# A change to a kernel

A Trainium2 kernel in raw Bass. Each change is traced through the code before it is run; then its result is given, and at the end why.

## The inputs

From the reference program:

~~~python
D_MODEL = 1024
BATCH = 1
SEQ = 256
DEPTH = 1
DEC_BATCH = 8
DEC_SEQ = 4
PAST_LEN = 2048
PAGE_SIZE = 128
H_A = 4
DK_A = 128
DV_A = 128
D_A = H_A * DK_A
DV_TOT_A = H_A * DV_A
HGRN_CHUNK = 64
H_B = 8
HD_B = 64
D_B = H_B * HD_B
LORA_W = 64
LORA_A = 64
LORA_G = 128
RW_START = 2 * D_A + 2 * DV_TOT_A
RW_COLS = 3 * D_B + LORA_W + LORA_A + LORA_G
GATE_START = RW_START + RW_COLS
D_IN = GATE_START + 2 * D_MODEL
N_EXPERTS = 32
TOP_K = 4
D_FF = 1024
SWIGLU_LIMIT = 7.0
SWIGLU_ALPHA = 1.702
MOE_BLOCK = 128
EPS = 1e-6
RWKV_GN_EPS = 64e-5
kernel_name = "hgrn2_rwkv7_gated_moe_decode_step"
_drawn_inputs = setup_inputs
def setup_inputs(seed: int = 0) -> dict:
    key = jax.random.key(seed)
    ks = jax.random.split(key, 32)
    def nrm(k, shape, scale):
        return jax.random.normal(k, shape, jnp.float32) * scale
    return {
        "x_prompt": nrm(ks[0], (BATCH, SEQ, D_MODEL), 1.0),
        "x_sample": nrm(ks[1], (DEC_BATCH, DEC_SEQ, D_MODEL), 1.0),
        "state_hgrn": nrm(ks[2], (DEPTH, DEC_BATCH, H_A, DK_A, DV_A), 0.5),
        "state_rwkv": nrm(ks[3], (DEPTH, DEC_BATCH, H_B, HD_B, HD_B), 0.3),
        "state_shift": nrm(ks[4], (DEPTH, DEC_BATCH, D_MODEL), 1.0),
        "norm1_w": 1.0 + nrm(ks[5], (DEPTH, D_MODEL), 0.02),
        "w_in": nrm(ks[6], (DEPTH, D_MODEL, D_IN), D_MODEL ** -0.5),
        "hgrn_lb_logits": nrm(ks[7], (DEPTH + 1, D_A), 0.5),
        "hgrn_gnorm_w": 1.0 + nrm(ks[8], (DEPTH, DV_A), 0.02),
        "rwkv_mu": jax.random.uniform(ks[9], (DEPTH, RW_COLS), jnp.float32),
        "rwkv_w0": nrm(ks[10], (DEPTH, D_B), 0.5),
        "rwkv_w2": nrm(ks[11], (DEPTH, LORA_W, D_B), 0.5 * LORA_W ** -0.5),
        "rwkv_a0": nrm(ks[12], (DEPTH, D_B), 0.1),
        "rwkv_a2": nrm(ks[13], (DEPTH, LORA_A, D_B), 0.5 * LORA_A ** -0.5),
        "rwkv_g2": nrm(ks[14], (DEPTH, LORA_G, D_B), LORA_G ** -0.5),
        "rwkv_k_k": 0.85 + nrm(ks[15], (DEPTH, D_B), 0.02),
        "rwkv_k_a": 1.0 + nrm(ks[16], (DEPTH, D_B), 0.02),
        "rwkv_r_k": nrm(ks[17], (DEPTH, H_B, HD_B), 0.1),
        "rwkv_ln_w": 1.0 + nrm(ks[18], (DEPTH, D_B), 0.02),
        "rwkv_ln_b": nrm(ks[19], (DEPTH, D_B), 0.02),
        "w_branch_a": nrm(ks[20], (DEPTH, DV_TOT_A, D_MODEL), DV_TOT_A ** -0.5),
        "w_branch_b": nrm(ks[21], (DEPTH, D_B, D_MODEL), D_B ** -0.5),
        "w_out": nrm(ks[22], (DEPTH, D_MODEL, D_MODEL), D_MODEL ** -0.5),
        "norm2_w": 1.0 + nrm(ks[23], (DEPTH, D_MODEL), 0.02),
        "router_w": nrm(ks[24], (DEPTH, D_MODEL, N_EXPERTS), D_MODEL ** -0.5),
        "router_b": nrm(ks[25], (DEPTH, N_EXPERTS), 0.01),
        "expert_w_gu": nrm(ks[26], (DEPTH, N_EXPERTS, D_MODEL, 2 * D_FF), D_MODEL ** -0.5),
        "expert_b_gu": nrm(ks[27], (DEPTH, N_EXPERTS, 2 * D_FF), 0.01),
        "expert_w_down": nrm(ks[28], (DEPTH, N_EXPERTS, D_FF, D_MODEL), D_FF ** -0.5),
        "expert_b_down": nrm(ks[29], (DEPTH, N_EXPERTS, D_MODEL), 0.01),
        "final_norm_w": 1.0 + nrm(ks[30], (D_MODEL,), 0.02),
    }
def setup_inputs(seed=0):
    import zlib
    import numpy as np
    out = dict(_drawn_inputs(seed))
    spreads = {}
    factors = {'rwkv_k_k': 3.53, 'expert_b_gu': 8.0, 'expert_b_down': 8.0, 'final_norm_w': 2.764}
    for name, (base, spread) in spreads.items():
        noise = np.random.default_rng([zlib.crc32(name.encode()), seed]).standard_normal(out[name].shape)
        drawn = base * np.exp(spread * noise) if base else spread * noise
        out[name] = __import__('jax').numpy.asarray(drawn.astype(out[name].dtype))
    for name, factor in factors.items():
        out[name] = (out[name] * factor).astype(out[name].dtype)
    return out
~~~

## The kernel

This version passes the check below. Parts that the changes do not touch are left out, as marked.

~~~python
from contextlib import ExitStack
import concourse.bass as bass
from concourse import mybir
P = 128
F32 = mybir.dt.float32
I32 = mybir.dt.int32
BF16 = mybir.dt.bfloat16
U32 = mybir.dt.uint32
ALU = mybir.AluOpType
ACT = mybir.ActivationFunctionType
AX = mybir.AxisListType
D = 1024
KT = D // P
NP_, NS = 256, 32
NB, TS = 8, 4
NT = NP_ + NS
NX = NT + NB
TILES = [(0, 128), (128, 128), (256, 32)]
HA, DA = 4, 128
HB, DB = 8, 64
DR = HB * DB
C = 32
NC_P = NP_ // C
FM = 4 * NT
NE, TOPK = 32, 4
DFF = 1024
EPS = 1e-6
GN_EPS = 64e-5
LIMIT, ALPHA = 7.0, 1.702
W_SCALE = -0.6065306597126334
SLOTS = 64
OVER = (NT * TOPK) // (SLOTS + 1)
BLOCKS = NE + OVER
TABS = BLOCKS + 2
TW = 7
RING, CH = 12, 2048
RING_MIX = 4
CPC = 256
N_IN = 23
MIX_CHUNKS = N_IN + 4 + 4
ECH = 12
def bcast(ap, shape):
    return ap.to_broadcast(shape)
def layer_kernel(nc, x_prompt, x_sample, state_hgrn, state_rwkv, state_shift, norm1_w, w_in, hgrn_lb_logits,
# ... lines 45 to 49 left out
    with ctx:
        def sb(name, cols, dt=F32, rows=P):
            return ctx.enter_context(nc.sbuf_tensor(name, [rows, cols], dt))
        def sem(name):
            return ctx.enter_context(nc.semaphore(name))
# ... lines 55 to 57 left out
        def take(n):
            a = arena[:, at[0]:at[0] + n]
            at[0] += n
            return a
        ident = take(128)
# ... lines 63 to 66 left out
        before = take(128)
# ... lines 68 to 96 left out
        PL, HR, ZR = scratch[:, 0:5952], scratch[:, 5952:11072], scratch[:, 11072:16384]
# ... lines 98 to 104 left out
        par_rows = scratch[:, 11072 + 3 * D:11072 + 3 * D + 128]
# ... lines 106 to 121 left out
        bank = [ctx.enter_context(nc.psum_tensor(f"bank{i}", [P, 512], F32)) for i in range(8)]
        late = sb("late", 136)
        lt = [0]
        def ltake(n):
            a = late[:, lt[0]:lt[0] + n]
            lt[0] += n
            return a
# ... lines 129 to 133 left out
        ramp = ones64
        ramp_i = fm[11].bitcast(I32)[:, 0:2 * SLOTS]
        rw_sb = fm[9][:, 512:512 + KT * NE]
        tab = fm[11][:, 720:720 + TABS * TW]
        st2 = ltake(96)
        st3 = ltake(24)
        gselc, selc = ltake(2 * TW)[:, :], st3[:, 15:18]
# ... lines 141 to 149 left out
        def rtake(n):
            a = arena[:, rt[0]:rt[0] + n]
            rt[0] += n
            return a
        lg, v8, i8f, gk = rtake(96), rtake(24), rtake(24), rtake(12)
        gsum, Mk, M, Rk = rtake(6), rtake(384), rtake(96), rtake(96)
        dst_e, off_e, dest, Ck = rtake(96), rtake(NE), rtake(12), rtake(NE)
        nov, ovend, ramp64, btf = rtake(NE), rtake(NE), rtake(64), rtake(64)
        wte, pmod = rtake(96), rtake(1)
        qk, inb, sk = (rtake(3 * TABS * TOPK) for _ in range(3))
        le = qk[:, 0:(TABS - NE) * NE]
        wT = fm[1][0:NE, 0:NT]
        bt = ctx.enter_context(nc.sbuf_tensor("block_table", [1, 64], I32))
        nblk = ctx.enter_context(nc.sbuf_tensor("block_count", [1, 2], I32))
        i8 = ctx.enter_context(nc.sbuf_tensor("expert_index", [P, 24], U32))
        braw = arena[:, off_lora:off_lora + 2 * DFF]
        bdn = arena[0:NE, off_lnw:off_lnw + D]
        bgu3 = fm[6][:, 0:DFF].bitcast(BF16)
# ... lines 168 to 172 left out
        sel, gsel = fm[11][:, 0:3 * SLOTS], fm[11][:, 256:256 + 6 * SLOTS]
        ind = fm[11][:, 640:704].bitcast(BF16)
        smp_dram = nc.dram_tensor("smp_dram", [HB, NB, TS, 6, DB], F32, kind="Internal").ap()
        ysm_dram = nc.dram_tensor("ysm_dram", [2, HB, NB, TS, 32], F32, kind="Internal").ap()
        names = {}
        def S(name):
            if name not in names:
                names[name] = sem(name)
            return names[name]
        counts = {}
        def done(ins, name):
            ins.then_inc(S(name), 1)
            counts[name] = counts.get(name, 0) + 1
            return counts[name]
        def done_wait(eng, ins, name):
            eng.wait_ge(S(name), done(ins, name))
# ... lines 189 to 195 left out
        def mix_chunk(n):
            s = n % RING_MIX if n < N_IN + 6 else n - (N_IN + 6) + RING_MIX
            slot = ring[:, s * CH:(s + 1) * CH]
            if n < N_IN:
                return slot.rearrange("p (k c) -> p k c", k=KT), v_in[:, :, starts[n]:starts[n] + CPC]
            n -= N_IN
            src, k0 = [(ba, 0), (ba, 2), (bb, 0), (bb, 2), (wo, 0), (wo, 2), (wo, 4), (wo, 6)][n]
            return slot.rearrange("p (k c) -> p k c", k=2), src[:, k0:k0 + 2, :]
        v_gu = expert_w_gu[0].rearrange("e (k p) c -> e p k c", p=P)
        v_dn = expert_w_down[0].rearrange("e (k p) c -> e p k c", p=P)
        def w_slot(c):
            s = c + RING_MIX if c < KT else c - KT
            return ring[:, s * CH:(s + 1) * CH]
        def w_load(eng, e, c):
            if c < KT:
                eng.dma_start(w_slot(c), v_gu[bass.ds(e, 1), :, c, :].rearrange("e p c -> (e p) c")).then_inc(w_loaded[c], 16)
            else:
                k = 2 * (c - KT)
                eng.dma_start(w_slot(c).rearrange("p (k c) -> p k c", k=2),
                              v_dn[bass.ds(e, 1), :, k:k + 2, :].rearrange("e p k c -> (e p) k c")).then_inc(w_loaded[c], 16)
        def w_wait(c, i):
            mixer = int(c < 2) if c < KT else len(range(c - KT, MIX_CHUNKS - 2, RING_MIX))
            return i * 16 + 16 * (mixer + 1)
        def acc(t, half):
            return bank[2 + 2 * t + half][:, :] if t < 2 else bank[7][NS * half:NS * half + NS, :]
        block = ctx.enter_context(nc.Block())
        def pj_after(n):
            return 2 * (n + 1) if n < 11 else 22 + 3 * (n - 10) if n < 15 else 34 + 2 * (n - 14)
        E_BLOCK = 34
        @block.sync
        def _(sp):
            for t, (o, n) in enumerate(TILES):
                src = x_prompt[0, o:o + n, :] if t < 2 else x_sample.rearrange("b t d -> (b t) d")
                sp.dma_start(xs[0:n, t, :], src).then_inc(S(f"x_loaded{t}"), 16)
            sp.dma_start(xn[NS:NS + NB, 2, :], state_shift[0]).then_inc(S("shift_loaded"), 16)
            sp.dma_start(norm_bc, norm1_w.partition_broadcast(P)).then_inc(S("norm_loaded"), 16)
            for n in list(range(N_IN + 4)) + [N_IN + 6, N_IN + 7, N_IN + 4, N_IN + 5]:
                if n == N_IN + 6:
                    sp.wait_ge(S("oa_done"), 3)
                    for t, (o, rows) in enumerate(TILES):
                        src = x_prompt[0, o:o + rows, :] if t < 2 else x_sample.rearrange("b t d -> (b t) d")
                        sp.dma_start(xr[0:rows, t, :], src).then_inc(S("xr_loaded"), 16)
                    sp.dma_start(norm_bc, norm2_w.partition_broadcast(P)).then_inc(S("norm_loaded"), 16)
                    sp.wait_ge(S("rws_out"), 32)
                if n >= RING_MIX and n < N_IN + 6:
                    m = n - RING_MIX
                    if m < N_IN:
                        sp.wait_ge(S("pj_done"), pj_after(m))
                    else:
                        sp.wait_ge(S("branch"), 8)
                dst, src = mix_chunk(n)
                sp.dma_start(dst, src).then_inc(ring_loaded[n % RING_MIX] if n < N_IN + 6 else w_loaded[n - N_IN - 6], 16)
            sp.wait_ge(S("ob_var"), 3)
            for x in (0, 2, 3):
                sp.dma_start(braw[NE * x:NE * x + NE, :], expert_b_gu[0]).then_inc(S("braw_loaded"), 16)
            sp.wait_ge(S("merged"), 8)
            sp.dma_start(bdn, expert_b_down[0]).then_inc(S("bdn_loaded"), 16)
            sp.wait_ge(S("rwp_out"), 16)
            sp.wait_ge(S("ysm_st"), 32)
            for c in range(2, KT):
# ... lines 256 to 260 left out
            sp.dma_start(norm_bc, final_norm_w.partition_broadcast(P)).then_inc(S("norm_loaded"), 16)
            sp.wait_ge(S("blocks"), 1)
            with sp.Fori(0, sp.value_load(nblk[0:1, 1:2], min_val=NE - 1, max_val=TABS - 2)) as i:
                e = sp.value_load(bt[0:1, bass.ds(i + 1, 1)], min_val=0, max_val=NE - 1)
# ... lines 265 to 267 left out
            for t, (o, rows) in enumerate(TILES):
                sp.wait_ge(S("xn_done"), 6 + t + 1)
                dst = y_prompt[0, o:o + rows, :] if t < 2 else y_sample.rearrange("b t d -> (b t) d")
                sp.dma_start(dst, xr[0:rows, t, :]).then_inc(S("y_out"), 16)
            sp.wait_ge(S("shift_out"), 32)
            sp.wait_ge(S("hgrn_out"), 32)
# ... lines 274 to 277 left out
        def _(pe):
            mm = nc.tensor.matmul
            def chunk_ready(n):
                if n < N_IN + 6:
                    pe.wait_ge(ring_loaded[n % RING_MIX], 16 * (n // RING_MIX + 1))
                else:
                    pe.wait_ge(w_loaded[n - N_IN - 6], 16)
            pe.wait_ge(S("ident"), 1)
            for t, (o, n) in enumerate(TILES):
                pe.wait_ge(S("xn_done"), t + 1)
                if t == 2:
                    pe.wait_ge(S("shift_loaded"), 16)
                rows = n if t < 2 else NS + NB
                for k in range(KT):
                    b = bank[2 * t + k // 4] if t < 2 else bank[4]
                    c = (k % 4) * 128 if t < 2 else k * 40
                    i = nc.tensor.transpose(b[:, c:c + rows], xn[0:rows, t, k * P:(k + 1) * P], ident[0:rows, 0:rows])
                    if k % 4 == 3 and (t < 2 or k == 7):
                        done(i, "xT_done")
            pe.wait_ge(S("par_loaded"), 16 * 9)
            done(nc.tensor.transpose(bank[5][:, 0:42], par_rows[0:42, :], ident[0:42, 0:42]), "par_T")
            xv = xnT.rearrange("p (k t) -> p k t", k=KT)
            def project(k, n, j, cols):
                slot, _ = mix_chunk(n)
                b = bank[k % 4] if k < E_BLOCK else bank[k % 2]
                for kt in range(KT):
                    i = mm(b[:, 0:cols], slot[:, kt, j * P:(j + 1) * P], xv[:, kt, 0:cols], start=(kt == 0), stop=(kt == KT - 1))
                done(i, "pj_done")
            def bank_free(k):
                if k >= E_BLOCK:
                    pe.wait_ge(S("pj_evac"), max(E_BLOCK, k - 1))
                elif k >= 4:
                    pe.wait_ge(S("pj_evac"), k - 3)
            pe.wait_ge(S("xT_evac"), 5)
            for k in range(22):
                n = k // 2
                if k % 2 == 0:
                    chunk_ready(n)
                bank_free(k)
                project(k, n, k % 2, NX if k < 14 else NT)
                if k == 17:
                    pe.wait_ge(S("masks"), 1)
                    pe.wait_ge(S("lora_in"), 1)
                    for q in range(4):
                        if q >= 2:
                            pe.wait_ge(S("lora_evac"), q - 1)
                        mm(bank[4 + q % 2][:, 0:NT], lora[0:64, q * P:(q + 1) * P], waT[0:64, :], start=True, stop=True)
                        done(mm(bank[6 + q % 2][:, 0:NT], lora[64:128, q * P:(q + 1) * P], waT[64:128, :],
                                start=True, stop=True), "lora_done")
                    for q in range(4):
# ... lines 328 to 370 left out
            def f4(a, h, o, n):
                return a[:, h * NT + o:h * NT + o + n]
# ... lines 373 to 445 left out
            AR = arena[:, off3 + 5 * FM:off3 + 7 * FM].rearrange("p (a t) -> p a t", a=2)
# ... lines 447 to 450 left out
            def gate_tile():
                k = gate_k[0]
                if k >= E_BLOCK + 16:
                    return
                gate_k[0] += 1
                n = 15 + (k - E_BLOCK) // 2
                if k % 2 == 0:
                    chunk_ready(n)
                bank_free(k)
                project(k, n, k % 2, NT)
            for u in range(4):
# ... lines 462 to 534 left out
                for c in range(4):
                    r = slice(C * c, C * c + C)
                    for hh in range(4):
                        h, s, hp = 4 * G + hh, 64 * (hh % 2), hh // 2
                        W, TA = wta[r, hh * P:hh * P + 64], wta[r, hh * P + 64:(hh + 1) * P]
# ... lines 540 to 576 left out
            def gated_T(t, src, b):
                rows = TILES[t][1]
                for q in range(4):
                    i = nc.tensor.transpose(b[:, q * P:q * P + rows], src[0:rows, t * 512 + q * P:t * 512 + (q + 1) * P],
                                            ident[0:rows, 0:rows])
                done(i, "gated_T")
# ... lines 583 to 609 left out
            def w_out_tile(t):
                o, rows = TILES[t]
                for kt in range(KT):
                    if t == 0 and kt % 2 == 0:
                        chunk_ready(N_IN + 4 + kt // 2)
                    slot, _ = mix_chunk(N_IN + 4 + kt // 2)
                    if t == 0:
                        pe.wait_ge(S("merged"), kt + 1)
                    for h in range(2):
                        i = mm(acc(t, h), mT[:, kt * NT + o:kt * NT + o + rows], slot[:, kt % 2, h * 512:(h + 1) * 512],
                               start=False, stop=True, skip_group_check=True)
                done(i, "wo_done")
            def x2_T(t):
                rows = TILES[t][1]
                pe.wait_ge(S("xn_done"), 3 + t + 1)
                if t == 1:
                    pe.wait_ge(S("x2T_evac"), 2)
                for k in range(KT):
                    b, c = (bank[k // 4], (k % 4) * P) if t < 2 else (bank[6], k * NS)
                    i = nc.tensor.transpose(b[:, c:c + rows], x2[0:rows, t, k * P:(k + 1) * P], ident[0:rows, 0:rows])
                    if k % 4 == 3 and (t < 2 or k == 7):
                        done(i, "x2T")
# ... lines 632 to 645 left out
            for t, (o, rows) in enumerate(TILES):
                for s in range(t + 1):
                    n = TILES[s][1]
                    i = mm(bank[6][0:rows, t * NE:(t + 1) * NE], (before if s == t else ones)[0:n, 0:rows],
                           M[0:n, s * NE:(s + 1) * NE], start=(s == 0), stop=(s == t))
            for s, (o, n) in enumerate(TILES):
                i = mm(bank[6][:, 3 * NE:4 * NE], ones[0:n, :], M[0:n, s * NE:(s + 1) * NE], start=(s == 0), stop=(s == 2))
            done(i, "ranks")
            def pick():
                for t, (o, rows) in enumerate(TILES):
                    for h in range(2):
                        i = mm(bank[6][64 * h:64 * h + 64, :], sel[0:rows, t * SLOTS:(t + 1) * SLOTS],
                               x2[0:rows, t, h * 512:(h + 1) * 512], start=(t == 0), stop=(t == 2), skip_group_check=True)
                i.then_inc(S("picked"), 1)
            def pick_T():
                for q in range(4):
                    i = nc.tensor.transpose(bank[6][:, q * P:(q + 1) * P], xg[:, q * P:(q + 1) * P], ident)
                i.then_inc(S("picked_T"), 1)
            def lhs_cols(a, kt):
                c = (kt % 4) * P + SLOTS * (kt // 4)
                return a[:, c:c + SLOTS]
            pe.wait_ge(S("weights_ready"), 1)
            for t, (o, rows) in enumerate(TILES):
                i = nc.tensor.transpose(bank[0][0:NE, o:o + rows], wte[0:rows, t * NE:(t + 1) * NE], ident[0:rows, 0:rows])
            done(i, "wT")
            pe.wait_ge(S("bdn_loaded"), 16)
            pe.wait_ge(S("wT_evac"), 1)
            for t, (o, rows) in enumerate(TILES):
                for h in range(2):
                    mm(acc(t, h), wT[:, o:o + rows], bdn[:, h * 512:(h + 1) * 512], start=False, stop=True, skip_group_check=True)
            def add():
                for t, (o, rows) in enumerate(TILES):
                    for h in range(2):
                        ins = mm(acc(t, h), GT[:, o:o + rows], yo[:, h * 512:(h + 1) * 512], start=False, stop=True,
                                 skip_group_check=True)
                ins.then_inc(S("added"), 1)
            pe.wait_ge(S("sel_ready"), 1)
            pick()
            pe.wait_ge(S("xg_evac"), 1)
            pick_T()
            pe.wait_ge(S("bgu3"), 1)
            pairs = pe.value_load(nblk[0:1, 0:1], min_val=NE // 2, max_val=TABS // 2)
            with pe.Fori(0, pairs) as i:
                for x in range(2):
                    pe.wait_ge(S("rows_evac"), i * 2 + x + 1)
                    if x == 1:
                        for t, (o, rows) in enumerate(TILES):
                            ins = nc.tensor.transpose(bank[6][:, o:o + rows], gsel[0:rows, t * P:(t + 1) * P], ident[0:rows, 0:rows])
                        ins.then_inc(S("gt_T"), 1)
                    for c in range(KT):
                        pe.wait_ge(w_loaded[c], i * 32 + (w_wait(c, 0) + 16 * x))
                        if c == 3:
                            if x == 0:
                                pe.wait_ge(S("gsel_ready"), i + 1)
                            for q in (0, 2, 1, 3):
                                mm(bank[q % 2][64 * (q // 2):64 * (q // 2) + 64, :], ind[:, x * SLOTS:(x + 1) * SLOTS],
                                   bgu3[:, q * 512:(q + 1) * 512], start=False, stop=False, skip_group_check=True)
                        for q in (0, 2, 1, 3):
                            if c == 0 and q == 1:
                                pe.wait_ge(S("y_evac"), i * 4 + 2 * x + 2)
                            ins = mm(bank[q % 2][64 * (q // 2):64 * (q // 2) + 64, :], lhs_cols(xT, c),
                                     w_slot(c)[:, q * 512:(q + 1) * 512], start=(c == 0), stop=(c == KT - 1), skip_group_check=True)
                        ins.then_inc(w_used, 1)
                    pe.wait_ge(S("sel_ready"), i * 2 + x + 2)
                    pe.wait_ge(S("gt_evac"), i + 1 + x)
                    pick()
# ... lines 712 to 734 left out
        def _(act):
            def fn(out, in_, f, **kw):
                return nc.scalar.activation(out, in_, f, **kw)
            nc.scalar.preload_act_table_set("natural_log_exp_and_others")
            r = 0
            for a in (rwkv_mu[0], rwkv_w0[0], rwkv_a0[0], rwkv_k_k[0], rwkv_k_a[0], None, hgrn_lb_logits[0], hgrn_lb_logits[1]):
                src = rwkv_r_k[0].rearrange("(q h) n -> q (h n)", q=4) if a is None else a.rearrange("(r p) -> r p", p=P)
                n = src.shape[0]
                act.dma_start(par_rows[r:r + n, :], src).then_inc(S("par_loaded"), 16)
                r += n
            act.dma_start(gn_bc, hgrn_gnorm_w.partition_broadcast(P)).then_inc(S("par_loaded"), 16)
            xv = xnT.rearrange("p (k t) -> p k t", k=KT)
            for t, (o, n) in enumerate(TILES):
# ... lines 748 to 755 left out
            for e in range(5):
# ... lines 757 to 762 left out
                done(i, "xT_evac")
            act.wait_ge(S("par_T"), 1)
            fn(npar, bank[5][:, 0:42], ACT.Copy, scale=-1.0)
            done(fn(par, bank[5][:, 0:42], ACT.Copy), "par")
# ... lines 767 to 780 left out
            def recip(a):
                done_wait(act, fn(a, a, ACT.Ln, bias=ones[0:a.shape[0], 0:1]), "act_step")
                done(fn(a, a, ACT.Exp, scale=-1.0), "recip")
# ... lines 784 to 788 left out
            def evac_qf(k):
                act.wait_ge(S("pj_done"), k + 1)
                b, q = bank[k % 4][:, 0:NT], (k - 14) % 4
                cols = slice(q * NT, (q + 1) * NT)
                if k < 18:
                    fn(fm[10][:, cols], b, ACT.Copy)
                    i = fn(fm[11][:, cols], b, ACT.Exp, scale=-1.0)
                else:
                    i = fn(z0[:, cols], b, ACT.Exp, scale=-1.0)
                done(i, "pj_evac")
            def evac_ig(k):
                act.wait_ge(S("pj_done"), k + 1)
                n, t = 11 + (k - 22) // 3, (k - 22) % 3
                rows, dst = TILES[t][1], (hiT if n < 13 else hgT)
                c = t * 512 + CPC * ((n - 11) % 2)
                done(fn(dst[0:rows, c:c + CPC], bank[k % 4][0:rows, 0:CPC], ACT.Copy), "pj_evac")
# ... lines 805 to 828 left out
            done(fn(wS.rearrange("p (q t) -> p q t", q=4), fm[3].rearrange("p (q t) -> p q t", q=4)[:, :, NP_:NT], ACT.Exp), "rw_exp")
            evac_ig(24)
            act.wait_ge(S("rw_cex"), 1)
            done(fn(fm[3], fm[3], ACT.Exp), "rw_exp")
            done(fn(fm[8], fm[7], ACT.Exp), "rw_exp")
            done(fn(fm[7], fm[7], ACT.Exp, scale=-1.0), "rw_exp")
            for k in range(25, 28):
                evac_ig(k)
            act.wait_ge(S("bonus_done"), 1)
            fn(rkb[:, 0:16], bank[6][:, 0:16], ACT.Copy)
            done(fn(rkb[0:NS, 16:24], bank[6][0:NS, 16:24], ACT.Copy), "bonus_evac")
            for t, (o, rows) in enumerate(TILES):
                act.wait_ge(S("g_done"), t + 1)
                done(fn(gT[0:rows, t * 512:(t + 1) * 512], bank[(4, 5, 7)[t]][0:rows, :], ACT.Copy), "g_evac")
            for a in range(6):
                act.wait_ge(S("smp_T"), a + 1)
                b = bank[(4, 5, 7)[a % 3]]
                if a == 5:
                    fn(vT[0:NS, 1024:1536], b[0:NS, :], ACT.Copy)
                done(fn(stm[0:NS, a * 512:(a + 1) * 512], b[0:NS, :], ACT.Copy), "smp_evac")
            for k in range(28, 34):
                evac_ig(k)
            act.wait_ge(S("hg_f"), 1)
            done(fn(fm[3], z0, ACT.Ln), "hg_log")
            act.wait_ge(S("hg_b"), 1)
            done(fn(fm[11], fm[3], ACT.Exp), "hg_exp")
            done(fn(fm[1], fm[3], ACT.Exp, scale=-1.0), "hg_exp")
            done(fn(fm[0], fm[9], ACT.Exp), "hg_exp")
            act.wait_ge(S("hg_rev"), 1)
            done(fn(fm[9], fm[9], ACT.Exp), "hg_exp")
            for n3, t in enumerate((0, 2, 1)):
                act.wait_ge(S("hg_kT"), n3 + 1)
                rows = TILES[t][1]
                done(fn(ktT[0:rows, :], bank[2][0:rows, :], ACT.Copy), "hg_kT_evac")
                if t == 2:
                    act.wait_ge(S("hg_oT"), 1)
                    done(fn(aT[:, P:2 * P], bank[4][:, 0:P], ACT.Copy), "hg_oT_evac")
                act.wait_ge(S("hg_o"), n3 + 1)
                src = bank[5] if t == 2 else bank[2]
                if n3:
# ... lines 869 to 880 left out
            def gate_evac():
                k = gate_k[0]
                gate_k[0] += 1
                g = k - E_BLOCK
                act.wait_ge(S("pj_done"), k + 1)
                done(fn(gate[g // 4][:, (g % 4) * NT:(g % 4 + 1) * NT], bank[k % 2][:, 0:NT], ACT.Exp, scale=-1.0), "pj_evac")
# ... lines 887 to 900 left out
            def ob_rstd(n3, t):
                r = slice(0, TILES[t][1])
                act.wait_ge(S("ob_var"), n3 + 1)
                done_wait(act, fn(st2[r, 72 + 8 * t:80 + 8 * t], st2[r, 48 + 8 * t:56 + 8 * t], ACT.Ln, scale=1.0 / DB,
                                  bias=epsc[r, 1:2]), "act_step")
                done(fn(st2[r, 72 + 8 * t:80 + 8 * t], st2[r, 72 + 8 * t:80 + 8 * t], ACT.Exp, scale=-0.5), "ob_rstd")
# ... lines 907 to 938 left out
            act.dma_start(rwkv_p[0, 0].rearrange("h v k -> v h k"), PM[0:64, 0:512].rearrange("p (h k) -> p h k", h=HB))\
               .then_inc(S("rwp_out"), 16)
            def evac_T(br, dst):
                for t, (o, rows) in enumerate(TILES):
                    act.wait_ge(S("gated_T"), 3 * br + t + 1)
                    done(fn(dst.rearrange("p (q t) -> p q t", q=4)[:, :, o:o + rows],
                            bank[5 + t].rearrange("p (q t) -> p q t", q=4)[:, :, 0:rows], ACT.Copy), "gated_T_evac")
# ... lines 946 to 965 left out
            def x2_evac(t):
                for k0 in (0, 4) if t < 2 else (0,):
                    act.wait_ge(S("x2T"), 2 * t + k0 // 4 + 1)
                    if t < 2:
                        i = fn(x2v[:, k0:k0 + 4, 128 * t:128 * t + 128], bank[k0 // 4].rearrange("p (k t) -> p k t", k=4), ACT.Copy)
                    else:
                        i = fn(x2v[:, :, NP_:NT], bank[6][:, 0:KT * NS].rearrange("p (k t) -> p k t", k=KT), ACT.Copy)
                    done(i, "x2T_evac")
# ... lines 974 to 980 left out
            done(fn(gk, gk, ACT.Exp), "gk_exp")
            act.wait_ge(S("wT"), 1)
            fn(wT, bank[0][0:NE, 0:NT], ACT.Copy).then_inc(S("wT_evac"), 1)
            act.wait_ge(S("picked"), 1)
            fn(xg, bank[6][:, :], ACT.Copy).then_inc(S("xg_evac"), 1)
            act.wait_ge(S("picked_T"), 1)
            fn(xT, bank[6][:, :], ACT.Copy).then_inc(S("rows_evac"), 1)
            act.wait_ge(S("blocks"), 1)
            pairs = act.value_load(nblk[0:1, 0:1], min_val=NE // 2, max_val=TABS // 2)
            nc.scalar.preload_act_table_set("sigmoid_and_others")
# ... lines 991 to 1000 left out
                    def rows_T():
                        act.wait_ge(S("picked_T"), i * 2 + x + 2)
                        fn(xT, bank[6][:, :], ACT.Copy).then_inc(S("rows_evac"), 1)
# ... lines 1004 to 1015 left out
        def _(dve):
            v = nc.vector
            def step(ins, name="dve_step"):
                done_wait(dve, ins, name)
            def pc(a, c):
                return a[:, c:c + 1]
            def quarter(a, q):
                return a[:, q * NT:(q + 1) * NT]
# ... lines 1024 to 1084 left out
            def chunk_last(a):
                a4 = a.rearrange("p (q t) -> p q t", q=4)
                return (a4[:, :, 0:NP_].rearrange("p q (c j) -> p q c j", j=C)[:, :, :, C - 1],
                        a4[:, :, NP_:NT].rearrange("p q (c j) -> p q c j", j=TS)[:, :, :, TS - 1])
# ... lines 1089 to 1101 left out
            def chunks(a):
                a4 = a.rearrange("p (q t) -> p q t", q=4)
                return (a4[:, :, 0:NP_].rearrange("p q (c j) -> p q c j", j=C),
                        a4[:, :, NP_:NT].rearrange("p q (c j) -> p q c j", j=TS))
# ... lines 1106 to 1129 left out
            def hg_mask(n3, t):
                dve.wait_ge(S("hg_scores"), n3 + 1)
                if t < 2:
                    i = v.tensor_tensor(aT.rearrange("p (h t) -> p h t", h=4), bank[3].rearrange("p (h t) -> p h t", h=4),
                                        bcast(incl.unsqueeze(1), [P, 4, P]), ALU.mult)
                else:
                    i = v.tensor_tensor(aT[0:NS, 0:P].rearrange("p (h t) -> p h t", h=4),
                                        bank[3][0:NS, 0:P].rearrange("p (h t) -> p h t", h=4),
                                        bcast(smask[0:NS, :].unsqueeze(1), [NS, 4, NS]), ALU.mult)
                step(i, "hg_a")
            def hg_states(t):
                if t:
                    dve.wait_ge(S("hg_o"), 1)
                for c in range(4):
                    g = 4 * t + c
                    dve.wait_ge(S("hg_kv"), g + 1)
                    for h in range(HA):
                        a, b = (g % 5) * 512 + h * P, ((g + 1) % 5) * 512 + h * P
                        i = v.scalar_tensor_tensor(out=sH[:, b:b + P], in0=sH[:, a:a + P], scalar=pc(gamH, h * 16 + g),
                                                   in1=bank[4 + c][:, h * P:(h + 1) * P], op0=ALU.mult, op1=ALU.add)
                    step(i, "hg_state")
# ... lines 1151 to 1174 left out
            def heads(a, t, n, h=HB):
                return a[0:n, t * 512:(t + 1) * 512].rearrange("p (h c) -> p h c", h=h)
            def gate_a(t):
                n = TILES[t][1]
                c = slice(t * 512, (t + 1) * 512)
                dve.wait_ge(S("oa_in"), 1)
                step(v.tensor_tensor(hgT[0:n, c], hgT[0:n, c], sgT[0:n, c], ALU.mult))
                step(v.tensor_tensor(heads(hgT, t, n, HA), heads(hgT, t, n, HA), bcast(gn_bc[0:n, :].unsqueeze(1), [n, HA, DA]), ALU.mult))
                for h in range(HA):
                    a = slice(t * 512 + h * DA, t * 512 + (h + 1) * DA)
                    i = v.scalar_tensor_tensor(out=oH[0:n, a], in0=oH[0:n, a], scalar=stat[0:n, 24 + 4 * t + h:25 + 4 * t + h],
                                               in1=hgT[0:n, a], op0=ALU.mult, op1=ALU.mult)
                step(i, "oa_done")
            def center_b(t):
                n = TILES[t][1]
                if t == 2:
                    dve.wait_ge(S("ysm_ld"), 32)
                y = heads(yO, t, n)
                sums, means = st2[0:n, 8 * t:8 * t + 8], st2[0:n, 24 + 8 * t:32 + 8 * t]
                step(v.tensor_reduce(sums, y, AX.X, ALU.add))
                step(v.tensor_scalar(means, sums, 1.0 / DB, None, ALU.mult))
                step(v.tensor_tensor(y, y, bcast(means.unsqueeze(2), [n, HB, DB]), ALU.subtract))
                step(v.tensor_tensor(sqy[0:n, :], yO[0:n, t * 512:(t + 1) * 512], yO[0:n, t * 512:(t + 1) * 512], ALU.mult))
                step(v.tensor_reduce(st2[0:n, 48 + 8 * t:56 + 8 * t], sqy[0:n, :].rearrange("p (h c) -> p h c", h=HB), AX.X, ALU.add),
                     "ob_var")
# ... lines 1200 to 1261 left out
            for n in range(16):
                dve.wait_ge(S("branch"), n + 1)
                dve.wait_ge(S("sgate"), n // 4 + 1)
                dst, sg = mT[:, (n % 8) * NT:(n % 8 + 1) * NT], quarter(gate[n // 4], n % 4)
                if n < 8:
                    step(v.tensor_tensor(dst, bank[n % 2][:, 0:NT], sg, ALU.mult), "br_evac")
                else:
                    step(v.tensor_tensor(btmp, bank[n % 2][:, 0:NT], sg, ALU.mult), "br_evac")
                    step(v.tensor_tensor(dst, dst, btmp, ALU.add), "merged")
            dve.wait_ge(S("norm_loaded"), 32)
            def norm_rows(n, dst):
                for t, (o, rows) in enumerate(TILES):
                    dve.wait_ge(S("rstd"), 3 * n + t + 1)
                    for h in range(2):
                        src = acc(t, h) if t < 2 else res2[0:rows, h * 512:(h + 1) * 512]
                        i = v.scalar_tensor_tensor(out=dst[0:rows, t, h * 512:(h + 1) * 512], in0=src, scalar=st3[0:rows, 12 + t:13 + t],
                                                   in1=norm_bc[0:rows, h * 512:(h + 1) * 512], op0=ALU.mult, op1=ALU.mult)
                    step(i, "xn_done")
            norm_rows(1, x2)
            dve.wait_ge(S("ramp"), 1)
            dve.wait_ge(S("logits"), 1)
            v.tensor_tensor(lg[0:NS, 64:96], bank[1][0:NS, 64:96], rb_bc[0:NS, :], ALU.add)
# ... lines 1284 to 1295 left out
            k4 = [P, 3, TOPK, NE]
            step(v.tensor_tensor(M4, bcast(top.unsqueeze(3), k4), bcast(ramp[:, 0:NE].unsqueeze(1).unsqueeze(1), k4), ALU.is_equal))
            step(v.tensor_reduce(M.rearrange("p (t e) -> p t e", t=3), Mk.rearrange("p (t k e) -> p t e k", t=3, k=TOPK), AX.X, ALU.add),
                 "chosen")
# ... lines 1300 to 1303 left out
            step(v.reciprocal(gsum[:, 3:6], gsum[:, 0:3]))
            step(v.tensor_tensor(gk3, gk3, bcast(gsum[:, 3:6].unsqueeze(2), [P, 3, TOPK]), ALU.mult))
            W4 = sk[:, 0:3 * TOPK * NE].rearrange("p (t k e) -> p t k e", t=3, k=TOPK)
            step(v.tensor_tensor(W4, M4, bcast(gk3.unsqueeze(3), k4), ALU.mult))
            step(v.tensor_reduce(wte.rearrange("p (t e) -> p t e", t=3), W4.rearrange("p t k e -> p t e k"), AX.X, ALU.add), "weights_ready")
            dve.wait_ge(S("ranks"), 1)
            v.tensor_copy(Rk[:, 0:64], bank[6][:, 0:64])
            v.tensor_copy(Rk[0:NS, 64:96], bank[6][0:NS, 64:96])
            step(v.tensor_copy(Ck, bank[6][:, 96:128]))
            step(v.tensor_scalar(nov, Ck, float(SLOTS), None, ALU.is_gt))
            for j in range(2, (NT - 1) // SLOTS + 1):
                step(v.scalar_tensor_tensor(out=nov, in0=Ck, scalar=float(SLOTS * j), in1=nov, op0=ALU.is_gt, op1=ALU.add))
            step(v.tensor_tensor_scan(ovend, ones[:, 0:NE], nov, 0.0, ALU.mult, ALU.add))
            le3, j3 = le.rearrange("p (j e) -> p j e", e=NE), [P, TABS - NE, NE]
            v.tensor_copy(btf[:, 0:NE], ramp[:, 0:NE])
            v.tensor_scalar(Ck[0:1, 0:OVER], ramp[0:1, 0:OVER], 2.0, ovend[0:1, NE - 1:NE], ALU.mult, ALU.is_lt)
            step(v.tensor_tensor(le3, bcast(ovend.unsqueeze(1), j3), bcast(ramp[:, 0:TABS - NE].unsqueeze(2), j3), ALU.is_le))
            step(v.tensor_reduce(btf[:, NE:TABS], le3, AX.X, ALU.add))
            v.tensor_reduce(gsum[0:1, 1:2], Ck[0:1, 0:OVER], AX.X, ALU.add)
            step(v.tensor_scalar(btf[:, 0:TABS], btf[:, 0:TABS], float(NE - 1), None, ALU.min))
            v.tensor_copy(bt[0:1, 0:TABS], btf[0:1, 0:TABS])
            v.tensor_scalar(nblk[0:1, 0:1], gsum[0:1, 1:2], float(NE // 2), None, ALU.add)
            step(v.tensor_scalar(nblk[0:1, 1:2], gsum[0:1, 1:2], 2.0, float(NE - 1), ALU.mult, ALU.add), "blocks")
            step(v.tensor_tensor(off_e, ovend, nov, ALU.subtract))
            step(v.scalar_tensor_tensor(out=off_e, in0=off_e, scalar=float(SLOTS), in1=ramp64[:, 0:NE], op0=ALU.mult, op1=ALU.subtract))
            step(v.tensor_scalar(off_e, off_e, float(SLOTS * (NE - 1)), None, ALU.add))
            d3, r3 = (a.rearrange("p (t e) -> p t e", t=3) for a in (dst_e, Rk))
            e3 = [P, 3, NE]
            step(v.scalar_tensor_tensor(out=d3, in0=r3, scalar=float(SLOTS), in1=bcast(off_e.unsqueeze(1), e3),
                                        op0=ALU.is_ge, op1=ALU.mult))
            step(v.tensor_tensor(d3, d3, r3, ALU.add))
# ... lines 1335 to 1338 left out
            q4, in4, s4 = (a.rearrange("p (t b k) -> p t b k", t=3, b=TABS) for a in (qk, inb, sk))
            tab3 = tab.rearrange("p (b s) -> p s b", s=TW)
            step(v.tensor_tensor(q4, bcast(dest.rearrange("p (t k) -> p t k", t=3).unsqueeze(2), b4),
                                 bcast(ramp64[:, 0:TABS].unsqueeze(1).unsqueeze(3), b4), ALU.subtract))
            step(v.tensor_scalar(inb, qk, 0.0, None, ALU.is_ge))
            step(v.scalar_tensor_tensor(out=inb, in0=qk, scalar=float(SLOTS), in1=inb, op0=ALU.is_lt, op1=ALU.mult))
            step(v.scalar_tensor_tensor(out=sk, in0=qk, scalar=1.0, in1=inb, op0=ALU.add, op1=ALU.mult))
            step(v.tensor_reduce(tab3[:, 0:3, :], s4, AX.X, ALU.add))
            step(v.tensor_scalar(tab3[:, 0:3, :], tab3[:, 0:3, :], -1.0, None, ALU.add))
            step(v.tensor_tensor(s4, in4, bcast(gk3.unsqueeze(2), b4), ALU.mult))
            step(v.tensor_reduce(tab3[:, 3:6, :], s4, AX.X, ALU.add))
            step(v.tensor_scalar(tab3[:, 6, :], btf[:, 0:TABS], pmod, None, ALU.is_equal))
            def onehot(out, c0, w, slots, weights=None):
                for t, (o, rows) in enumerate(TILES):
                    dst, src, s1 = out[0:rows, t * w + c0:t * w + c0 + SLOTS], ramp[0:rows, 0:SLOTS], slots[0:rows, t:t + 1]
                    if weights is None:
                        i = v.tensor_scalar(dst, src, s1, None, ALU.is_equal)
                    else:
                        i = v.tensor_scalar(dst, src, s1, weights[0:rows, t:t + 1], ALU.is_equal, ALU.mult)
                return i
            step(onehot(sel, 0, SLOTS, tab[:, 0:3]), "sel_ready")
            LOOP_STEPS = 7
            with dve.Fori(0, dve.value_load(nblk[0:1, 0:1], min_val=NE // 2, max_val=TABS // 2)) as i:
                v.tensor_copy(gselc, tab[:, bass.ds(i * (2 * TW), 2 * TW)]).then_inc(S("loop_step"), 1)
                dve.wait_ge(S("loop_step"), i * LOOP_STEPS + 1)
                for x in range(2):
                    v.tensor_scalar(ind[:, x * SLOTS:(x + 1) * SLOTS], ones[:, 0:SLOTS],
                                    gselc[:, x * TW + 6:x * TW + 7], None, ALU.mult)
                    ins = onehot(gsel, x * SLOTS, P, gselc[:, x * TW:x * TW + 3], gselc[:, x * TW + 3:x * TW + 6])
                ins.then_inc(S("gsel_ready"), 1)
                dve.wait_ge(S("gsel_ready"), i + 1)
                for x in range(2):
                    dve.wait_ge(S("picked"), i * 2 + x + 1)
                    v.tensor_copy(selc, tab[:, bass.ds(i * (2 * TW) + TW * (x + 1), 3)]).then_inc(S("loop_step"), 1)
                    dve.wait_ge(S("loop_step"), i * LOOP_STEPS + 3 * x + 2)
                    onehot(sel, 0, SLOTS, selc).then_inc(S("sel_ready"), 1)
                    dve.wait_ge(S("sel_ready"), i * 2 + x + 2)
                    dve.wait_ge(w_used, i * (2 * ECH) + (ECH * x + KT))
                    for b in range(2):
                        ins = v.tensor_scalar(glu[:, b * 256:(b + 1) * 256], bank[b][:, 0:512:2], LIMIT, None, ALU.min)
                    ins.then_inc(S("glu_ready"), 1)
                    for b in range(2):
# ... lines 1381 to 1393 left out
        def _(pool):
            g = nc.gpsimd
            def step(ins, name="pool_step"):
                done_wait(pool, ins, name)
# ... lines 1398 to 1416 left out
            step(g.memset(scan_mask, 1.0))
            def sel(out, op, base, pattern, mult, fill):
                return g.affine_select(out=out, in_=out, compare_op=op, fill=fill, base=base, pattern=pattern,
                                       channel_multiplier=mult)
# ... lines 1421 to 1466 left out
            def row_sums(out):
                w = DB // 2
                while w >= 1:
                    o = T3[:, :, 0:w] if w > 1 else out.unsqueeze(2)
                    step(g.tensor_tensor(o, T3[:, :, 0:w], T3[:, :, w:2 * w], ALU.add))
                    w //= 2
            def k_row(t, a):
                c = (t * 6 + a) * DB
                return bcast(vec_s[:, c:c + DB].unsqueeze(1), [P, 32, DB])
            def v_col(a):
                return bcast(a.unsqueeze(2), [P, 32, DB])
# ... lines 1478 to 1508 left out
            step(g.tensor_scalar(ramp64, ramp[:, 0:64], float(SLOTS), None, ALU.mult), "ramp")
# ... lines 1510 to 1521 left out
_INS = ("x_prompt", "x_sample", "state_hgrn", "state_rwkv", "state_shift", "norm1_w", "w_in", "hgrn_lb_logits", "hgrn_gnorm_w",
# ... lines 1523 to 1525 left out
_OUTS = ((1, NP_, D), (NB, TS, D), (1, 1, HA, DA, DA), (1, 1, HB, DB, DB), (1, 1, D), (1, NB, HA, DA, DA), (1, NB, HB, DB, DB),
         (1, NB, D))
def kernel(**inputs):
# ... lines 1529 to 1534 left out
    for name in _INS:
        a = _np.ascontiguousarray(inputs[name])
        arrays[f"in_{name}_dram"] = a
        args.append(nc.dram_tensor(f"in_{name}_dram", a.shape, _mybir.dt.from_np(a.dtype), kind="ExternalInput").ap())
    for i, shape in enumerate(_OUTS):
        args.append(nc.dram_tensor(f"out_{i}_dram", shape, _mybir.dt.float32, kind="ExternalOutput").ap())
# ... lines 1541 to 1544 left out
~~~

## The check

Each version is built for the chip and then run in the instruction-level simulator with its race detector on. The run must end, and the outputs must be finite and agree with the reference within bounds. A version can fail by a data race, a semaphore race, a deadlock, NaN or inf, wrong values, a read of memory that it has not written, or a refusal by the build. The simulator fills memory that was never written with NaN and refuses most reads of bytes that still belong to an earlier tile.

## Change 1, to the kernel above

~~~diff
--- before.py
+++ after.py
@@ -664,13 +664,8 @@
             def lhs_cols(a, kt):
                 c = (kt % 4) * P + SLOTS * (kt // 4)
                 return a[:, c:c + SLOTS]
-            pe.wait_ge(S("weights_ready"), 1)
-            for t, (o, rows) in enumerate(TILES):
-                i = nc.tensor.transpose(bank[0][0:NE, o:o + rows], wte[0:rows, t * NE:(t + 1) * NE], ident[0:rows, 0:rows])
-            done(i, "wT")
-            pe.wait_ge(S("bdn_loaded"), 16)
-            pe.wait_ge(S("wT_evac"), 1)
-            for t, (o, rows) in enumerate(TILES):
+            def b_down(t):
+                o, rows = TILES[t]
                 for h in range(2):
                     mm(acc(t, h), wT[:, o:o + rows], bdn[:, h * 512:(h + 1) * 512], start=False, stop=True, skip_group_check=True)
             def add():
@@ -679,10 +674,19 @@
                         ins = mm(acc(t, h), GT[:, o:o + rows], yo[:, h * 512:(h + 1) * 512], start=False, stop=True,
                                  skip_group_check=True)
                 ins.then_inc(S("added"), 1)
+            pe.wait_ge(S("weights_ready"), 1)
+            for t, (o, rows) in enumerate(TILES):
+                i = nc.tensor.transpose(bank[0][0:NE, o:o + rows], wte[0:rows, t * NE:(t + 1) * NE], ident[0:rows, 0:rows])
+            done(i, "wT")
             pe.wait_ge(S("sel_ready"), 1)
             pick()
+            pe.wait_ge(S("bdn_loaded"), 16)
+            pe.wait_ge(S("wT_evac"), 1)
+            b_down(0)
             pe.wait_ge(S("xg_evac"), 1)
             pick_T()
+            b_down(1)
+            b_down(2)
             pe.wait_ge(S("bgu3"), 1)
             pairs = pe.value_load(nblk[0:1, 0:1], min_val=NE // 2, max_val=TABS // 2)
             with pe.Fori(0, pairs) as i:
@@ -694,7 +698,7 @@
                         ins.then_inc(S("gt_T"), 1)
                     for c in range(KT):
                         pe.wait_ge(w_loaded[c], i * 32 + (w_wait(c, 0) + 16 * x))
-                        if c == 3:
+                        if c == 6:
                             if x == 0:
                                 pe.wait_ge(S("gsel_ready"), i + 1)
                             for q in (0, 2, 1, 3):
@@ -846,16 +850,19 @@
                 if a == 5:
                     fn(vT[0:NS, 1024:1536], b[0:NS, :], ACT.Copy)
                 done(fn(stm[0:NS, a * 512:(a + 1) * 512], b[0:NS, :], ACT.Copy), "smp_evac")
-            for k in range(28, 34):
-                evac_ig(k)
             act.wait_ge(S("hg_f"), 1)
             done(fn(fm[3], z0, ACT.Ln), "hg_log")
+            for k in range(28, 30):
+                evac_ig(k)
             act.wait_ge(S("hg_b"), 1)
             done(fn(fm[11], fm[3], ACT.Exp), "hg_exp")
             done(fn(fm[1], fm[3], ACT.Exp, scale=-1.0), "hg_exp")
             done(fn(fm[0], fm[9], ACT.Exp), "hg_exp")
+            evac_ig(30)
             act.wait_ge(S("hg_rev"), 1)
             done(fn(fm[9], fm[9], ACT.Exp), "hg_exp")
+            for k in range(31, 34):
+                evac_ig(k)
             for n3, t in enumerate((0, 2, 1)):
                 act.wait_ge(S("hg_kT"), n3 + 1)
                 rows = TILES[t][1]
@@ -1268,6 +1275,14 @@
                 else:
                     step(v.tensor_tensor(btmp, bank[n % 2][:, 0:NT], sg, ALU.mult), "br_evac")
                     step(v.tensor_tensor(dst, dst, btmp, ALU.add), "merged")
+            def onehot(out, c0, w, slots, weights=None):
+                for t, (o, rows) in enumerate(TILES):
+                    dst, src, s1 = out[0:rows, t * w + c0:t * w + c0 + SLOTS], ramp[0:rows, 0:SLOTS], slots[0:rows, t:t + 1]
+                    if weights is None:
+                        i = v.tensor_scalar(dst, src, s1, None, ALU.is_equal)
+                    else:
+                        i = v.tensor_scalar(dst, src, s1, weights[0:rows, t:t + 1], ALU.is_equal, ALU.mult)
+                return i
             dve.wait_ge(S("norm_loaded"), 32)
             def norm_rows(n, dst):
                 for t, (o, rows) in enumerate(TILES):
@@ -1310,6 +1325,10 @@
             v.tensor_copy(Rk[:, 0:64], bank[6][:, 0:64])
             v.tensor_copy(Rk[0:NS, 64:96], bank[6][0:NS, 64:96])
             step(v.tensor_copy(Ck, bank[6][:, 96:128]))
+            R0, M0 = (a.rearrange("p (t e) -> p t e", t=3)[:, :, 0] for a in (Rk, M))
+            step(v.scalar_tensor_tensor(out=selc, in0=R0, scalar=1.0, in1=M0, op0=ALU.add, op1=ALU.mult))
+            step(v.tensor_scalar(selc, selc, -1.0, None, ALU.add))
+            step(onehot(sel, 0, SLOTS, selc), "sel_ready")
             step(v.tensor_scalar(nov, Ck, float(SLOTS), None, ALU.is_gt))
             for j in range(2, (NT - 1) // SLOTS + 1):
                 step(v.scalar_tensor_tensor(out=nov, in0=Ck, scalar=float(SLOTS * j), in1=nov, op0=ALU.is_gt, op1=ALU.add))
@@ -1348,15 +1367,6 @@
             step(v.tensor_tensor(s4, in4, bcast(gk3.unsqueeze(2), b4), ALU.mult))
             step(v.tensor_reduce(tab3[:, 3:6, :], s4, AX.X, ALU.add))
             step(v.tensor_scalar(tab3[:, 6, :], btf[:, 0:TABS], pmod, None, ALU.is_equal))
-            def onehot(out, c0, w, slots, weights=None):
-                for t, (o, rows) in enumerate(TILES):
-                    dst, src, s1 = out[0:rows, t * w + c0:t * w + c0 + SLOTS], ramp[0:rows, 0:SLOTS], slots[0:rows, t:t + 1]
-                    if weights is None:
-                        i = v.tensor_scalar(dst, src, s1, None, ALU.is_equal)
-                    else:
-                        i = v.tensor_scalar(dst, src, s1, weights[0:rows, t:t + 1], ALU.is_equal, ALU.mult)
-                return i
-            step(onehot(sel, 0, SLOTS, tab[:, 0:3]), "sel_ready")
             LOOP_STEPS = 7
             with dve.Fori(0, dve.value_load(nblk[0:1, 0:1], min_val=NE // 2, max_val=TABS // 2)) as i:
                 v.tensor_copy(gselc, tab[:, bass.ds(i * (2 * TW), 2 * TW)]).then_inc(S("loop_step"), 1)
~~~

### Trace

1. Hunks in order.
 - PE: the `b_down` helper replaces the inline bias loop (`wT`, `bdn`, banks 2-5 and 7).
 - PE: `sel_ready`, `pick()` (bank 6) now come before the `bdn_loaded` and `wT_evac` waits; `b_down(1)`, `b_down(2)` follow `pick_T()`.
 - PE loop: the bias matmuls (`ind`, `bgu3`, banks 0/1) and the `gsel_ready` wait move from `c == 3` to `c == 6`.
 - ACT: `evac_ig(28..33)` is spread among the `hg_log`/`hg_exp` operations.
 - DVE: `onehot` is defined earlier.
 - DVE: `selc` and `sel` for block 0 are computed right after `Ck`, with the first `sel_ready`. The later `sel_ready` step after `tab` is deleted.

2. Values of the early selection. `M0` and `R0` are [P,3] views of expert 0's columns. `(R0+1)*M0-1` gives the rank where expert 0 was chosen and -1 elsewhere. A rank of 70 gives 70, which matches none of ramp values 0..63. The old path for block 0 is `q = dest - 0`, `inb` for 0 <= q < 64, then sum of `(q+1)*inb` minus 1. For expert 0 with rank below 64, the printed `is_ge` term is zero and the printed part of `dest` is the rank (lines 1335-1338 are left out). The two agree on what is printed.

3. Is `Rk` complete when read? Two unwaited copies write it, then `step(v.tensor_copy(Ck, ...))` waits for a later VectorE instruction. The Trainium skill's TensorE page gives VectorE's queue as strict FIFO, and its VectorE page says that a semaphore or an intervening operation removes the stale read. Both are present here. `Rk[NS:,64:96]` is not written by a printed line, but `onehot` reads `slots[0:rows]`, so those rows have no use in tile 2; the later `d3` read covers the same bytes. `selc` is `st3[:,15:18]`; norm 1 has read columns 12:15 and finished by then. Closes.

4. Is `sel` free to be written early? `sel` is `fm[11]` columns 0:192. `ramp_i` covers columns 0:128 and is Pool's source for `ramp`; DVE waited on `ramp` earlier, which Pool signals after using it. `gsel` starts at 256, `ind` at 640, `tab` at 720. In the loop, `sel` is rewritten only after `picked >= i*2+x+1`. Closes on the printed lines.

5. Bank 6 at `pick()`. It held the ranks in columns 0:128. DVE's three copies out precede `selc` and `sel_ready` 1, and PE waits for `sel_ready`. So matmul writes follow the reads. The first trip of `pick` uses start at t=0 for partitions 0:64 and 64:128, which are separate quadrants. ACT then copies to `xg` on `picked`; `pick_T` waits `xg_evac`. Closes. The aliases of `xg` and `xT` (lines 168 to 172) are left out, so their earlier writes cannot be checked.

6. Cycle between PE and ACT? PE raises `wT`, waits `sel_ready`, picks, waits `wT_evac`. ACT waits `wT`, raises `wT_evac`, waits `picked`. DVE raises `weights_ready` before it waits `ranks`, and neither needs the new order. `b_down(0)` reads `wT` after `wT_evac`; `b_down(1)` and `(2)` follow on the same queue. No cycle.

7. Count of `sel_ready`. One prologue increment, then two per trip. For i=0, x=0 PE waits 2; x=1 waits 3. For i=15, x=1 it waits 33, after 1+32 increments. The count is unchanged. The moment of value 1 is not: it now fires before everything from `nov` to `tab`. What did that value guarantee besides `sel`?

8. Consumers on PE after it:
 `pe.wait_ge(S("bgu3"), 1)`
 `pairs = pe.value_load(nblk[0:1, 0:1], min_val=NE // 2, max_val=TABS // 2)`.
 The writer is DVE: `v.tensor_scalar(nblk[0:1, 0:1], gsum[0:1, 1:2], float(NE // 2), None, ALU.add)`, followed by the step that raises `blocks`. SP waits `blocks` before its load and ACT waits `blocks` before its own. No printed PE line waits `blocks`. Before the change PE's `sel_ready >= 1` came from an instruction after the `nblk` writes on DVE, so it ordered this load.

9. Does another PE wait cover it now? `xg_evac` comes from ACT after `picked`, and ACT's `blocks` wait stands later than that copy and `rows_evac`. `wT_evac` is earlier still. `bdn_loaded` is raised by SP's DMA after `merged`, before SP waits `blocks`. `weights_ready` precedes `ranks`. The only other one is `bgu3`; its producer is not printed, but its data are `braw` and expert biases loaded after `ob_var`, with no need of block counts. So nothing printed orders PE's load of `nblk` after DVE's write. DVE still has `nov`, its repeats, the scan, `le3`, two reductions and the clamp to run, while PE has matmuls and transposes. Whichever comes first, the pair is unordered; an early load would take unwritten bytes as the trip count.

10. Bias at `c == 6`. c=0 starts the groups in banks 0 and 1, c=6 adds with `start=False`, c=7 stops. The sum is the same. `gsel_ready >= i+1` is met at x=0 before x=1 transposes `gsel`. DVE rewrites `ind` in the next trip only after `w_used >= 24i+20`, raised at x=1, c=7, later than c=6. In trip 0 and trip 15 alike that holds. DVE raises `gsel_ready` at its loop head without needing PE's c=3..5. Closes.

11. ACT evacuations. The calls remain 28, 29, then 30, then 31-33, so each `pj_evac` count keeps its k. `hg_exp` 1..4 no longer imply that 31-33 are evacuated, and banks 2 and 3 are later used by `hg_kT` and `hg_scores`. The PE waits before those writes fall in left-out lines (`hgrn_prompt`), so this stays undecided. `hg_f` is now awaited before evacuation 28; its DVE producer is also left out.

12. Weighing. Selection values, bank 6 and the `c == 6` move close. The fault that follows from printed lines is the early `sel_ready` releasing PE to read `nblk` while DVE may not have written it. It exists on every schedule as an unordered pair, so the race detector is expected to report it. An unwritten read of the same word is the timing-dependent face of it. The remaining chance of a pass lies in a left-out producer of `bgu3` that itself follows `blocks`. The forecast is a data race on `block_count`.

Verdict before the run: it fails with a data race (chance of passing: 14 in 100).

### Result

The version failed with a data race.

~~~text
RaceCondition: Single-core race (core 0)
READ(block_count) without proper synchronization with prior op WRITE(block_count) which is DVE instruction #383, but this READ is only synchronized with DVE instructions through #370.
Prior Instruction I-3752 : DVE TensorScalarPtr out=[dt.int32@block_count_set:[[2, 1], [1, 1]]] in=[dt.float32@arena_set+10879:[[28392, 1], [1, 1]], 16] op0=AluOpType.add reverse0=False op1=AluOpType.bypass reverse1=False apply_transpose=False is_tensor_scalar_addr=False is_scalar_tensor_tensor=False is_tensor_tensor_scan=False negate_second_output=False 
Current Instruction I-2071 :  PE TensorLoad wait:S[bgu3]>=1 out=[R[PE_tmp_load_block_count_2070]] in=[dt.int32@block_count_set:[[2, 1], [1, 1]]] 
~~~

## Trying a fix

Steps 7 to 9 of the trace found this fault. The message pairs PE's `TensorLoad` of `block_count`, gated by `wait:S[bgu3]>=1`, with DVE instruction #383; PE is synchronized through #370 only, likely the early `sel_ready`. The repair must supply `blocks >= 1` before PE's load.

~~~diff
--- before.py
+++ after.py
@@ -689,4 +689,5 @@
             b_down(2)
             pe.wait_ge(S("bgu3"), 1)
+            pe.wait_ge(S("blocks"), 1)
             pairs = pe.value_load(nblk[0:1, 0:1], min_val=NE // 2, max_val=TABS // 2)
             with pe.Fori(0, pairs) as i:
~~~

`blocks` is raised by the DVE step right after the `nblk[0:1, 0:1]` write, on the later `nblk[0:1, 1:2]` write, and SP and ACT already rely on it. It never needs PE beyond `ranks`, so no cycle arises, and it is only read at 1, so no count moves. The remaining risk is a second fault: banks 2 and 3 after the moved `evac_ig(31..33)`, whose PE waits are left out, or another DVE result that the old `sel_ready` covered. Chance of passing: 77 in 100.

The patched version passed the check.

The run confirms that the added wait clears the race and shows no second fault; it was not run on a chip. The patch cures the fault. It delays only PE's load of the trip count and what follows it, and keeps `pick()`, `pick_T()` and `b_down` ahead of `blocks`. The try's "likely" for #370 is borne out by a count of the printed DVE instructions. The moved evacuations and the `c == 6` move were not tested alone. The try ties banks 2 and 3 to `evac_ig(31..33)`, but by `bank[k % 4]` those calls empty banks 3, 0 and 1; bank 2 is emptied by `evac_ig(30)`, which also moved.

## Why change 1 failed

The rule that decides the case is that a read on one engine needs a wait raised after the write on the other engine. It comes from the message; the Trainium skill's architecture page likewise calls unsynchronised access to the same memory a real hazard. In the first kernel `sel_ready` came after `tab`, hence after `nblk`, and so protected PE's load. A chip could take a stale trip count (not run).

The trace in hindsight. The forecast was right. Steps 7 to 9 decided it, and they hold. The result settles step 9's doubt: `bgu3` did not order the load after the write. Step 2 left part of `dest` open, step 5 the earlier writes behind `xg` and `xT`, and step 11 the waits before banks 2 and 3 are reused. Step 11 names only 31-33 as no longer implied by `hg_exp`; counts 1 to 3 also no longer imply evacuation 30, which is the one that empties bank 2. Step 4 took Pool's use of `ramp_i` by inference. The patched version keeps all the edits of the change and passes in the simulator, which says nothing about the chip.

To carry over. When a semaphore increment is moved earlier on its engine, list the work that it used to follow and now precedes. For every later read or write on a waiting engine that conflicts with that work, register loads of loop bounds included, check that it is still ordered after that work, directly or through other waits.
